# A change to a kernel

A Trainium2 kernel in Tile. Each change is traced through the code before it is run; then its result is given, and at the end why.

## The reference

~~~python
import numpy as np
def setup_inputs():
    batch, m, k, n = 16, 512, 1024, 768
    return {
        "x": np.random.randn(batch, m, k).astype(np.float32),
        "weight": np.random.randn(k, n).astype(np.float32),
        "bias": np.random.randn(n).astype(np.float32),
        "residual": np.random.randn(batch, m, n).astype(np.float32),
    }
def reference(x: np.ndarray, weight: np.ndarray, bias: np.ndarray,
              residual: np.ndarray) -> np.ndarray:
    return (np.matmul(x, weight) + bias + residual).astype(np.float32)
import numpy as _np_drawn
_drawn = setup_inputs
def setup_inputs():
    _np_drawn.random.seed(127224572)
    return _drawn()
~~~

## The kernel

This version passes the check below.

~~~python
from contextlib import ExitStack
import concourse.bass as bass
import concourse.tile as tile
from concourse import mybir
from concourse._compat import with_exitstack
FP32 = mybir.dt.float32
BF16 = mybir.dt.bfloat16
U32 = mybir.dt.uint32
P = 128
Q = 32
G = 8
B = 4
ORDER = ("x0a w0 w1 bias x0b r0 x1a x1b r1 x2a x2b r2 x3a x3b r3 x4a x4b st0 st1 r4 x5a x5b r5 "
         "st2 x6a x6b r6 x7a x7b r7 st3 st4+ st6 st7a st7b st7c ").split()
PARTS = {"": (0, 8), "a": (0, 4), "b": (4, 8)}
LAST_PARTS = {"a": (0, 4), "b": (4, 6), "c": (6, 8)}
@with_exitstack
def kernel_body(
    ctx: ExitStack,
    tc: tile.TileContext,
    x: bass.AP,
    weight: bass.AP,
    bias: bass.AP,
    residual: bass.AP,
    out: bass.AP,
):
    nc = tc.nc
    with tc.tile_critical(name="all", no_gpsimd_drain=True), ExitStack() as es:
        emit(nc, es, x, weight, bias, residual, out)
def emit(nc, es, x, weight, bias, residual, out):
    x2d = x.flatten_outer_dims()
    res2d = residual.flatten_outer_dims()
    out2d = out.flatten_outer_dims()
    M, K = x2d.shape
    N = weight.shape[1]
    R = K // P
    KH = K // 2
    n_sub = M // P
    n_grp = n_sub // G
    n_bat = n_sub // B
    chunks = [(0, 512), (512, N - 512)]
    sp, act, dve, pool, pe = nc.sync, nc.scalar, nc.vector, nc.gpsimd, nc.tensor
    def sbuf(name, shape, dtype):
        return es.enter_context(nc.sbuf_tensor(name, shape, dtype))
    R_SLOT, X_SLOT = G * N, G * K
    X1, X0 = 4 * R_SLOT, 4 * R_SLOT + X_SLOT
    data = sbuf("data", [P, X0 + X_SLOT], FP32)
    w_sb = sbuf("w_sb", [P, R, N], BF16)
    bias_rows = sbuf("bias_rows", [P, N], FP32)
    bias_bc = sbuf("bias_bc", [P, N], FP32)
    xb = sbuf("xb", [P, 2, B, R // 2, 2 * Q, 2], BF16)
    tq = sbuf("tq", [P, B, R // 2, 2, Q], U32)
    xt = sbuf("xt", [P, 2, B, R // 2, P], U32)
    po = es.enter_context(nc.psum_tensor("po", [P, 4, 1024], FP32))
    sems = {}
    def sem(name):
        if name not in sems:
            sems[name] = es.enter_context(nc.semaphore(name))
        return sems[name]
    def wait(eng, name, value):
        eng.wait_ge(sem(name), value)
    class Rising:
        def __init__(self, eng, name, first, step):
            self.eng, self.name, self.step = eng, name, step
            self.reg = eng.alloc_register(f"r_{name}")
            eng.reg_mov(self.reg, first)
        def wait(self):
            self.eng.wait_ge(sem(self.name), self.reg)
            self.eng.reg_add(self.reg, self.reg, self.step)
    EV0, TM0 = 2, 1
    def group(ap, g):
        return ap[g * G * P:(g + 1) * G * P, :].rearrange("(p j) k -> p j k", p=P)
    def span(start, size):
        return data[:, start:start + size] if isinstance(start, int) else data[:, bass.ds(start, size)]
    def x_half(g, half):
        return span(X0 - (g % 2) * X_SLOT + half * (B * K), B * K).rearrange("p (t k) -> p t k", k=K)
    def r_home(g):
        return (g % 4) * R_SLOT + ((g + 1) // n_grp) * (X0 - 3 * R_SLOT)
    def r_rows(start, j, n):
        return span(start + j * N, n * N).rearrange("p (j n) -> p j n", n=N)
    w_stage = span(3 * R_SLOT, R * N).rearrange("p (r n) -> p r n", n=N)
    w_rows = weight.rearrange("(p r) n -> p r n", p=P)
    def xb_words(c):
        return xb[:, c].rearrange("p t j a r -> p (t j a r)").bitcast(U32).rearrange(
            "p (t j q a) -> p t j q a", t=B, j=R // 2, q=2)
    def cast_x(g, half, c):
        part = x_half(g, half)[:, :, c * KH:(c + 1) * KH]
        act.copy(out=xb[:, c],
                 in_=part.rearrange("p t (a j r) -> p t j a r", j=R // 2, r=2)).then_inc(sem("cast"), 1)
    def move_blocks(half, q):
        for m in range(P // Q):
            act.copy(out=xt[q * Q:(q + 1) * Q, half, :, :, m * Q:(m + 1) * Q],
                     in_=tq[m * Q:(m + 1) * Q, :, :, q]).then_inc(sem("mv"), 1)
    xa, xo = Rising(act, "xa", 16, 16), Rising(act, "xb", 16, 16)
    tm, tqs = Rising(act, "tm", 1, 1), Rising(act, "tq", 1, 1)
    with act.Fori(0, n_grp) as g:
        for half, loaded in ((0, xa), (1, xo)):
            loaded.wait()
            cast_x(g, half, 0)
            tm.wait()
            cast_x(g, half, 1)
            tqs.wait()
            for q in (0, 1):
                move_blocks(half, q)
    def transpose_blocks():
        dve.transpose(out=tq[:], in_=xb_words(0)).then_inc(sem("tq"), 1)
    def transpose_and_move(half):
        for q in (2, 3):
            words = xb_words(1)[:, :, :, q % 2]
            for m in range(P // Q):
                ins = dve.transpose(out=xt[q * Q:(q + 1) * Q, half, :, :, m * Q:(m + 1) * Q],
                                    in_=words[m * Q:(m + 1) * Q])
        ins.then_inc(sem("tm"), 1)
    def evacuate(home, j, n):
        rt = r_rows(home, j, n)
        dve.tensor_add(out=rt, in0=po[:, j % 4:j % 4 + n, :N], in1=rt).then_inc(sem("ev"), 1)
    dve.memset(bias_rows[:], 0.0).then_inc(sem("ev"), EV0)
    dve.sem_inc(sem("tm"), TM0)
    wait(dve, "bias", 16)
    dve.stream_shuffle(out=bias_bc[:], in_=bias_rows[:], mask=[0] * 32).then_inc(sem("bb"), 1)
    cast, pt, res = Rising(dve, "cast", 1, 1), Rising(dve, "pt", 2, 2), Rising(dve, "r", 16, 16)
    with dve.Fori(0, n_grp) as g:
        for half in (0, 1):
            cast.wait()
            transpose_blocks()
            cast.wait()
            transpose_and_move(half)
            if half == 0:
                with dve.If(g > 0):
                    home = r_home(g - 1)
                    for j in (4, 6):
                        pt.wait()
                        evacuate(home, j, 2)
            else:
                res.wait()
                home = r_home(g)
                for j in (0, 2):
                    pt.wait()
                    evacuate(home, j, 2)
    last = r_home(n_grp - 1)
    wait(dve, "pt", n_sub - 2)
    evacuate(last, 4, 2)
    wait(dve, "add", 29)
    for j in (6, 7):
        wait(dve, "pt", n_sub - G + 1 + j)
        evacuate(last, j, 1)
    ev_end = EV0 + n_sub // 2 + 1
    for h in (0, 1):
        part = slice(h * (R // 2), (h + 1) * (R // 2))
        wait(pool, f"w{h}", 16)
        pool.tensor_copy(out=w_sb[:, part, :], in_=w_stage[:, part, :]).then_inc(sem("wc"), 1)
    wait(pool, "bb", 1)
    def add_bias(t):
        rt = r_rows(r_home(t // G), t % G, 2)
        pool.tensor_add(out=rt, in0=rt,
                        in1=bias_bc[:, None, :].to_broadcast((P, 2, N))).then_inc(sem("add"), 1)
    adds = 0
    added = {}
    for t in range(0, n_sub - 2, 2):
        wait(pool, "ev", EV0 + t // 2 + 1)
        add_bias(t)
        adds += 1
        added[t + 1] = adds
        if t == n_sub - G - 2:
            wait(pool, "r", 16 * n_grp)
            add_bias(n_sub - 2)
            adds += 1
            assert adds == 29
    landed, stored = {}, 0
    def load_into(name):
        before = landed.get(name, 0)
        landed[name] = before + 16
        if before:
            wait(sp, name, before)
        return name
    for name in ORDER:
        into = name
        if name == "bias":
            wait(sp, "ev", EV0)
            src, dst = bias[None, :].to_broadcast((P // Q, N)), bias_rows[0:P:Q, :]
        elif name[0] == "w":
            k0 = int(name[1]) * (R // 2)
            src, dst = w_rows[:, k0:k0 + R // 2, :], w_stage[:, k0:k0 + R // 2, :]
        elif name[0] == "x":
            g, part = int(name[1]), name[2:]
            j0, j1 = PARTS[part]
            if g > 1 and part == "a":
                wait(sp, "cast", 2 * (2 * g - 2))
            if g == 3 and part == "a":
                wait(sp, "wc", 2)
            into = load_into(name[0] + part)
            src, dst = group(x2d, g)[:, j0:j1, :], x_half(g, j0 // B)
        elif name[0] == "r":
            g = int(name[1])
            if g == n_grp - 1:
                wait(sp, "cast", 2 * (2 * g))
            elif g > 3:
                wait(sp, f"st{g - 4}", 16)
            into = load_into("r")
            src, dst = group(res2d, g), r_rows(r_home(g), 0, G)
        else:
            g, part = int(name[2]), name[3:]
            n = 2 if part == "+" else 1
            j0, j1 = (LAST_PARTS if g == n_grp - 1 else PARTS)[part.strip("+")]
            end = (g + n - 1) * G + j1
            if end == n_sub:
                wait(sp, "ev", ev_end)
            else:
                wait(sp, "add", added[end - 1])
            src, dst = r_rows(r_home(g), j0, j1 - j0), group(out2d, g)[:, j0:j1, :]
            if n > 1:
                src = span(r_home(g), n * R_SLOT).rearrange("p (g k) -> p g k", g=n)
                dst = out2d[g * G * P:(g + n) * G * P, :].rearrange(
                    "(g p j) n -> p g (j n)", g=n, p=P)
            if g > 2:
                into, stored = "st", stored + 16
        sp.dma_start(out=dst, in_=src).then_inc(sem(into), 16)
    wait(sp, "st", stored)
    wait(pe, "wc", 2)
    mv, tm, ev = Rising(pe, "mv", 8, 8), Rising(pe, "tm", TM0 + 1, 1), Rising(pe, "ev", 1, 1)
    with pe.Fori(0, n_bat) as b:
        mv.wait()
        tm.wait()
        for i in range(B):
            if i % 2 == 0:
                ev.wait()
            words = xt[:, bass.ds(b % 2, 1), i].rearrange("p o j m -> p (o j) m").bitcast(
                BF16).rearrange("p j (m r) -> p j r m", r=2)
            for k in range(R):
                lhsT = words[:, k // 2, k % 2, :]
                for c, (n0, nl) in enumerate(chunks):
                    dst, rhs = po[:, i, n0:n0 + nl], w_sb[:, k, n0:n0 + nl]
                    if c == 0:
                        ins = pe.matmul(dst, lhsT=lhsT, rhs=rhs, start=(k == 0), stop=(k == R - 1))
                    else:
                        ins = pe.add_instruction(mybir.InstMatmult(
                            name=nc.get_next_instruction_name(),
                            ins=[pe.lower_ap(rhs), pe.lower_ap(lhsT, for_matmul_weights=True)],
                            outs=[pe.lower_ap(dst)],
                            start_tensor_calc=(k == 0),
                            stop_tensor_calc=(k == R - 1),
                            tile_size=(P, P), tile_position=(0, 0), ldweights=False))
            ins.then_inc(sem("pt"), 1)
_INS = ['x', 'weight', 'bias', 'residual']
_OUTS = [((16, 512, 768), 'float32')]
def kernel(**inputs):
    import numpy as _np
    import concourse.bacc as _bacc
    import concourse.tile as _tile
    from concourse import mybir as _mybir
    from concourse.bass_utils import run_bass_kernel_spmd as _run
    nc = _bacc.Bacc("TRN2", target_bir_lowering=False, num_devices=1)
    arrays, args = {}, []
    for name in _INS:
        a = _np.ascontiguousarray(inputs[name])
        if a.dtype.kind in "iu":
            a = a.astype(_np.int64)
        arrays[f"in_{name}_dram"] = a
        args.append(nc.dram_tensor(f"in_{name}_dram", a.shape, _mybir.dt.from_np(a.dtype), kind="ExternalInput").ap())
    for i, (shape, dtype) in enumerate(_OUTS):
        dt = _mybir.dt.from_np(_np.dtype(dtype))
        args.append(nc.dram_tensor(f"out_{i}_dram", shape, dt, kind="ExternalOutput").ap())
    with _tile.TileContext(nc) as tc:
        kernel_body(tc, *args)
    r = _run(nc, [arrays], core_ids=[0])
    got = tuple(r.results[0][f"out_{i}_dram"] for i in range(len(_OUTS)))
    return got[0]
~~~

## The check

Each version is built for the chip and then run in the instruction-level simulator with its race detector on. The run must end, and the outputs must be finite and agree with the reference within bounds. A version can fail by a data race, a semaphore race, a deadlock, NaN or inf, wrong values, a read of memory that it has not written, or a refusal by the build. The simulator fills memory that was never written with NaN and refuses most reads of bytes that still belong to an earlier tile. Tile gives a tile its slot at its first write; tiles of one tag take their slots in the order in which the code first writes them, while other ready work may be reordered; a deadlock over slots is found when the kernel is built. The race detector takes semaphore waits and drains, with what follows from them, as order. Queue order serves between TensorE's matmuls and transposes, except in the row-tile case below; on another engine it does not order a compute instruction's write after an earlier compute instruction's read, whatever the distance. It also counts as data races, when nothing orders them, two engines on one PSUM bank and 32-partition quadrant, reads included; two matmuls from different row tiles of one tiling mode into one bank and quadrant; and two Pool instructions in which different Q7 cores both read or both write the same 16 partitions, the cores being counted from each operand's start partition. A wait on an engine's compute instruction covers its earlier compute instructions. Most reads of SBUF or PSUM bytes last written under another tensor's name are refused, padding included.

## Change 1, to the kernel above

~~~diff
--- before.py
+++ after.py
@@ -10,9 +10,10 @@
 Q = 32
 G = 8
 B = 4
-ORDER = ("x0a w0 w1 bias x0b r0 x1a x1b r1 x2a x2b r2 x3a x3b r3 x4a x4b st0 st1 r4 x5a x5b r5 "
-         "st2 x6a x6b r6 x7a x7b r7 st3 st4+ st6 st7a st7b st7c ").split()
+ORDER = ("x0a bias w0 w1 x0b r0 x1a x1b r1 x2 r2 x3 r3 x4 st0 "
+         "st1 r4 x5 r5 x6 st2 x7 r6 st3 r7 st4+ st6 st7a st7b st7c").split()
 PARTS = {"": (0, 8), "a": (0, 4), "b": (4, 8)}
+WHOLE = 2
 LAST_PARTS = {"a": (0, 4), "b": (4, 6), "c": (6, 8)}
 @with_exitstack
 def kernel_body(
@@ -49,6 +50,7 @@
     bias_rows = sbuf("bias_rows", [P, N], FP32)
     bias_bc = sbuf("bias_bc", [P, N], FP32)
     xb = sbuf("xb", [P, 2, B, R // 2, 2 * Q, 2], BF16)
+    warm = sbuf("warm", [P, 1], FP32)
     tq = sbuf("tq", [P, B, R // 2, 2, Q], U32)
     xt = sbuf("xt", [P, 2, B, R // 2, P], U32)
     po = es.enter_context(nc.psum_tensor("po", [P, 4, 1024], FP32))
@@ -72,8 +74,8 @@
         return ap[g * G * P:(g + 1) * G * P, :].rearrange("(p j) k -> p j k", p=P)
     def span(start, size):
         return data[:, start:start + size] if isinstance(start, int) else data[:, bass.ds(start, size)]
-    def x_half(g, half):
-        return span(X0 - (g % 2) * X_SLOT + half * (B * K), B * K).rearrange("p (t k) -> p t k", k=K)
+    def x_rows(g, j, n):
+        return span(X0 - (g % 2) * X_SLOT + j * K, n * K).rearrange("p (t k) -> p t k", k=K)
     def r_home(g):
         return (g % 4) * R_SLOT + ((g + 1) // n_grp) * (X0 - 3 * R_SLOT)
     def r_rows(start, j, n):
@@ -84,13 +86,14 @@
         return xb[:, c].rearrange("p t j a r -> p (t j a r)").bitcast(U32).rearrange(
             "p (t j q a) -> p t j q a", t=B, j=R // 2, q=2)
     def cast_x(g, half, c):
-        part = x_half(g, half)[:, :, c * KH:(c + 1) * KH]
+        part = x_rows(g, half * B, B)[:, :, c * KH:(c + 1) * KH]
         act.copy(out=xb[:, c],
                  in_=part.rearrange("p t (a j r) -> p t j a r", j=R // 2, r=2)).then_inc(sem("cast"), 1)
     def move_blocks(half, q):
         for m in range(P // Q):
             act.copy(out=xt[q * Q:(q + 1) * Q, half, :, :, m * Q:(m + 1) * Q],
                      in_=tq[m * Q:(m + 1) * Q, :, :, q]).then_inc(sem("mv"), 1)
+    act.copy(out=warm[:], in_=nc.const_aps.tensor(0.0, [P, 1], FP32))
     xa, xo = Rising(act, "xa", 16, 16), Rising(act, "xb", 16, 16)
     tm, tqs = Rising(act, "tm", 1, 1), Rising(act, "tq", 1, 1)
     with act.Fori(0, n_grp) as g:
@@ -184,12 +187,13 @@
         elif name[0] == "x":
             g, part = int(name[1]), name[2:]
             j0, j1 = PARTS[part]
-            if g > 1 and part == "a":
+            if g > 1:
                 wait(sp, "cast", 2 * (2 * g - 2))
-            if g == 3 and part == "a":
+            if g == 3:
                 wait(sp, "wc", 2)
-            into = load_into(name[0] + part)
-            src, dst = group(x2d, g)[:, j0:j1, :], x_half(g, j0 // B)
+                sp.sem_inc(sem("xb"), 16 * (n_grp - WHOLE))
+            into = load_into("xb" if part == "b" else "xa")
+            src, dst = group(x2d, g)[:, j0:j1, :], x_rows(g, j0, j1 - j0)
         elif name[0] == "r":
             g = int(name[1])
             if g == n_grp - 1:
~~~

### Trace

1. The diff, hunk by hunk.
- `ORDER`: bias moves ahead of w0; x2 to x7 become whole-group loads; stores and residuals are reordered (r6 after x7, st3 before r7). `WHOLE = 2` is new.
- `warm`: a new SBUF tensor [128, 1] FP32, placed between xb and tq.
- `x_half` becomes `x_rows(g, j, n)`, an offset into `data`; `cast_x` uses it.
- A new `act.copy` into `warm` from a constant AP, before the ACT loop.
- The x branch: the `cast` and `wc` waits lose their part test; an `sp.sem_inc` on "xb"; target semaphore "xa" for whole loads.

2. Space. Per partition: data 40960*4 = 163840; w_sb 8*768*2 = 12288; bias_rows and bias_bc 3072 each; xb 8192; tq 4096; xt 16384. Sum 210944 bytes. The Trainium skill (SBUF) gives about 208 KiB usable, 212992 bytes, so 2048 were left. `warm` takes 4 bytes, or 32 if padded: 210976 or less. The margin still holds small constants. tq and xt keep 4-byte alignment in either case.

3. Addresses. R_SLOT = 6144, X_SLOT = 8192, X1 = 24576, X0 = 32768. `x_rows(g, half * B, B)` starts at X0 - (g%2)*8192 + half*4096 and spans 4096; the old form was `half * (B * K)`, also 4096. A whole load, `x_rows(g, 0, 8)`, covers 8192 elements: [32768, 40960) for even g, [24576, 32768) for odd g. Its source `group(x2d, g)[:, 0:8, :]` is [128, 8, 1024], and the destination has that same shape. The end 40960 equals the width of `data`. No use of `x_half` remains in the printed code.

4. The "xa" count. x0a raises it to 16. x1a waits 16 and raises it to 32; x2 waits 32 and raises it to 48; x3 waits 48 and raises it to 64; x7 waits 112 and raises it to 128. ACT waits 16, 32, 48, ..., 128, once per group. Two DMAs never share this semaphore in flight, because `load_into` waits for the earlier full count. Each ACT wait therefore has one DMA that meets it.

5. The "xb" count. x0b gives 16, x1b waits 16 and gives 32. ACT still waits 16, 32, 48, ..., 128 in its second half. Do the waits from 48 up get met? `sp.sem_inc(sem("xb"), 16 * (n_grp - WHOLE))` runs only at g == 3 and adds 96: 32 + 96 = 128, exactly the last wait.

6. Can that increment meet ACT's wait for 32 ahead of x1b? It follows `wait(sp, "cast", 2 * (2 * g - 2))`, which at g = 3 is 8. A group makes four casts, so cast 8 is the last cast of group 1, and ACT reached it only after its wait for xb 32. Both earlier DMAs have therefore landed and both earlier waits have passed. The order runs through a semaphore.

7. Do the early xb tokens let a second half be cast from bytes that have not landed? In group 2 ACT first passes xa 48, which is the whole of x2, rows 4 to 7 included; xb 48 then carries no data meaning. In group 7, xa 128 is the whole of x7. The first-half wait covers both halves for g >= 2.

8. Could group 2 stall, since its xb token comes only at x3? SP at x3 needs cast 8 (groups 0 and 1) and wc 2 (w0 and w1, issued earlier). Neither needs group 2. The increment also precedes `load_into`'s wait for xa 48. No cycle.

9. X slot reuse. x2 overwrites x0 after cast 4, which is all four casts of group 0. x3 overwrites x1 after cast 8; x6 overwrites x4 after cast 20; x7 overwrites x5 after cast 24. r7 goes to r_home(7) = 18432 + 14336 = 32768, over x6, after cast 28, the last of group 6. Since a cast's increment is attached to the copy that reads, the overwrites are ordered.

10. R slot reuse. w_stage is [18432, 24576), slot 3. r3 follows x3 on SP, and x3 waited wc 2 there, so Pool's reads of both halves are complete. r4, r5 and r6 wait st0, st1 and st2 at 16, and each of those stores precedes its load in the new order. Although r7 has no slot-3 home, st3 is now before it; the two touch different bytes.

11. Progress with the new order. DVE handles group g's first half only after evacuating tiles 0 to 3 of group g-1, which needs r(g-1). ACT's last cast of group g waits tm = 2g+2, the completion of that half. So cast 4g+4 needs x(g) and r(g-1).
- x4 needs cast 12: x2 and r1, both earlier, plus the xb token from x3, also earlier.
- st0 needs add 4: group 0 finished in DVE trip 1, so x1, r0. st1 needs add 8: x2, r1.
- x5 needs cast 16: x3, r2. x6 needs cast 20: x4, r3. st2 needs add 12: x3, r2.
- x7 needs cast 24: x5, r4, both issued. r6 then needs st2 and r 96.
- st3 needs add 16: x4, r3. r7 needs cast 28: x6, r5.
- st4+ needs `added[47]` = 24: x6, r5. st6 needs `added[55]` = 28: x7, r6. st7a needs 31 and st7b 32; Pool's add 29 waits r 128, which r7, already issued, supplies. st7c needs ev 35.
Every producer is earlier on SP or on an engine that depends only on earlier loads. PE and DVE counts are untouched.

12. Bias moved up. SP waits ev 2 before w0; only `dve.memset(...).then_inc(sem("ev"), EV0)` meets it, since evacuations need weights that SP has not issued. The memset waits for nothing, so SP goes on. DVE's shuffle still waits bias 16, and the DMA writes rows 0, 32, 64, 96 after the memset completes.

13. The `warm` copy. ACT reads a 4-byte constant per partition and writes 4 bytes that nobody reads, so no RAW or WAR arises with xb or tq. FP32 SBUF to SBUF is legal on ScalarE. Who writes the constant? The initialisation of `nc.const_aps` is not printed, and the Trainium skill does not say; the printed code gives no conflicting writer. A small residue of doubt stays here.

14. Operand and builder questions. `sem_inc` already appears as `dve.sem_inc(sem("tm"), TM0)`; SP is the engine meant for semaphore operations in the Trainium skill (overview). The amount 96 is a multiple of 16, keeping the DMA semaphore's step. A whole-group DMA has 128 partitions and 32 KiB runs, far from the 65,535-descriptor limit in the Trainium skill (DMA).

15. Weighing. No fault with a certain failure was found. The riskiest new access is ACT's read of rows 4 to 7 in groups 2 to 7 behind an xb count raised by hand; the line that closes it is `into = load_into("xb" if part == "b" else "xa")`, which puts the whole group behind the xa wait ACT takes first, and the cast wait of 8 keeps the hand-made increment clear of the older xb waits. The forecast is a pass, with the unseen constant and the mixed use of xb as remaining doubts.

Verdict before the run: it passes the check (chance of passing: 88 in 100).

### Result

The version passed the check. It also gave the right result on a Trainium2 chip.

## Why change 1 passed

A near version failed with a data race:

~~~text
RaceCondition: Single-core race (core 0)
WRITE(bias_bc) without proper synchronization with prior op WRITE(bias_bc) which is Activation instruction #1, but this WRITE is only synchronized with Activation instructions through #0.
Prior Instruction I-57 : ACT TensorCopy out=[dt.float32@bias_bc_set:[[768, 128], [1, 1]]] in=[dt.float32@const-float32-0.0_set:[[1, 128], [1, 1]]] 
Current Instruction I-104 : DVE StreamShuffle wait:S[bias]>=16 out=[dt.float32@bias_bc_set:[[768, 128], [1, 768]]] in=[dt.float32@bias_rows_set:[[768, 128], [1, 768]]] mask=(0, 0, 0, 0, 0, 0, 0, 0, 0, 0, 0, 0, 0, 0, 0, 0, 0, 0, 0, 0, 0, 0, 0, 0, 0, 0, 0, 0, 0, 0, 0, 0)  update:S[bb]++1
~~~

From that version to this one:

~~~diff
--- before.py
+++ after.py
@@ -51,4 +51,5 @@
     bias_bc = sbuf("bias_bc", [P, N], FP32)
     xb = sbuf("xb", [P, 2, B, R // 2, 2 * Q, 2], BF16)
+    warm = sbuf("warm", [P, 1], FP32)
     tq = sbuf("tq", [P, B, R // 2, 2, Q], U32)
     xt = sbuf("xt", [P, 2, B, R // 2, P], U32)
@@ -93,5 +94,5 @@
             act.copy(out=xt[q * Q:(q + 1) * Q, half, :, :, m * Q:(m + 1) * Q],
                      in_=tq[m * Q:(m + 1) * Q, :, :, q]).then_inc(sem("mv"), 1)
-    act.copy(out=bias_bc[:, 0:1], in_=nc.const_aps.tensor(0.0, [P, 1], FP32))
+    act.copy(out=warm[:], in_=nc.const_aps.tensor(0.0, [P, 1], FP32))
     xa, xo = Rising(act, "xa", 16, 16), Rising(act, "xb", 16, 16)
     tm, tqs = Rising(act, "tm", 1, 1), Rising(act, "tq", 1, 1)
~~~

The added ACT copy is the closest place to a break. It carries no `then_inc` and precedes every ACT wait, so no engine can wait on it directly. In this version it writes `out=warm[:]`, a tensor declared by `warm = sbuf("warm", [P, 1], FP32)` that no other printed line touches, so nothing needs ordering against it.

In the near version the same copy wrote `bias_bc[:, 0:1]`. DVE's `stream_shuffle` writes all 768 columns of `bias_bc` after waiting only `S[bias]>=16`. The message names the pair, I-57 on ACT and I-104 on DVE, and says that the DVE write is synchronized with Activation only through #0 while the prior write is #1. Bias comes from SP after DVE's memset, and no ACT increment enters that chain. The rule, two writes to the same bytes on two engines need a semaphore between them, comes from the message and the check.

The reworked x loads hold too: for g >= 2 the whole group lands on "xa", which ACT awaits first, and the hand-made 96 on "xb" follows `wait(sp, "cast", 2 * (2 * g - 2))`, 8 at g = 3, which is past ACT's wait for 32.

The trace in hindsight. The forecast was right. Steps 5 to 7 decide the semaphore part, and step 13 the copy: "writes 4 bytes that nobody reads". Step 13 checked RAW and WAR only; write against write, the near version's fault, went unnamed, though the separate tensor settles it.

Step 11 holds at "st2 needs add 12: x3, r2": adds 11 and 12 cover tiles 4 to 7 of group 2, which DVE evacuates in trip 3 after trip 2's `res.wait()`, and PE reaches them with x2 data; x3 is needed because that evacuation follows trip 3's first-half transposes. So x3, r2 stands.

The pass settles step 13's doubt about the constant's writer and step 14's `sem_inc` of 96; the chip run gave the right result too.

To carry over. When a change adds an engine copy with no increment ahead of that engine's waits, check every other engine's write of its destination bytes as well as the reads.
